# A change to a kernel

A Trainium2 kernel in raw Bass for eight cores. Each change is traced through the code before it is run; then its result is given, and at the end why.

## The inputs

From the reference program:

~~~python
D_MODEL = 1024
BATCH = 8
SEQ = 2048
DEPTH = 2
DEC_BATCH = 128
DEC_SEQ = 1
PAST_LEN = 16384
PAGE_SIZE = 128
N_MIXERS = 2
N_LAYERS_A = (DEPTH + 1) // 2
N_LAYERS_B = DEPTH // 2
D_FF = 2816
CONV_A_WIDTH = 31
CONV_B_WIDTH = 3
RMS_EPS = 1e-6
LN_EPS = 1e-5
FFN_RES_WEIGHT = 0.5
kernel_name = "hybrid_conformer_shortconv_decoder_step"
def setup_inputs(seed: int = 0) -> dict:
    key = jax.random.key(seed)
    ks = iter(jax.random.split(key, 32))
    f32 = jnp.float32
    D = D_MODEL
    def nrm(shape, scale):
        return jax.random.normal(next(ks), shape, f32) * scale
    def gain(shape):
        return 1.0 + 0.02 * jax.random.normal(next(ks), shape, f32)
    return {
        "x_prompt": nrm((BATCH, SEQ, D), 1.0),
        "x_sample": nrm((DEC_BATCH, DEC_SEQ, D), 1.0),
        "state_conv_a": nrm((N_LAYERS_A, DEC_BATCH, CONV_A_WIDTH - 1, D), 1.0),
        "state_conv_b": nrm((N_LAYERS_B, DEC_BATCH, CONV_B_WIDTH - 1, D), 1.0),
        "ffn1_norm": gain((DEPTH, D)),
        "ffn1_w_gate": nrm((DEPTH, D, D_FF), D ** -0.5),
        "ffn1_w_up": nrm((DEPTH, D, D_FF), D ** -0.5),
        "ffn1_w_down": nrm((DEPTH, D_FF, D), D_FF ** -0.5),
        "mix_norm": gain((DEPTH, D)),
        "ffn2_norm": gain((DEPTH, D)),
        "ffn2_w_gate": nrm((DEPTH, D, D_FF), D ** -0.5),
        "ffn2_w_up": nrm((DEPTH, D, D_FF), D ** -0.5),
        "ffn2_w_down": nrm((DEPTH, D_FF, D), D_FF ** -0.5),
        "final_norm": gain((D,)),
        "a_w_pw1": nrm((N_LAYERS_A, D, 2 * D), D ** -0.5),
        "a_b_pw1": nrm((N_LAYERS_A, 2 * D), 0.02),
        "a_w_dw": nrm((N_LAYERS_A, CONV_A_WIDTH, D), CONV_A_WIDTH ** -0.5),
        "a_b_dw": nrm((N_LAYERS_A, D), 0.02),
        "a_ln_g": gain((N_LAYERS_A, D)),
        "a_ln_b": nrm((N_LAYERS_A, D), 0.02),
        "a_w_pw2": nrm((N_LAYERS_A, D, D), D ** -0.5),
        "a_b_pw2": nrm((N_LAYERS_A, D), 0.02),
        "b_w_in": nrm((N_LAYERS_B, D, 3 * D), D ** -0.5),
        "b_w_conv": nrm((N_LAYERS_B, CONV_B_WIDTH, D), CONV_B_WIDTH ** -0.5),
        "b_w_out": nrm((N_LAYERS_B, D, D), D ** -0.5),
    }
~~~

## The kernel

This version passes the check below. Parts that the changes do not touch are left out, as marked.

~~~python
import contextlib
import numpy as np
import concourse.bass as bass
import concourse.mybir as mybir
from concourse.bass_utils import run_bass_kernel_spmd
F32 = mybir.dt.float32
BF16 = mybir.dt.bfloat16
U8 = mybir.dt.uint8
I16 = mybir.dt.int16
U32 = mybir.dt.uint32
AF = mybir.ActivationFunctionType
ALU = mybir.AluOpType
AX = mybir.AxisListType
NCORES = 8
D = 1024
DFF = 2816
SEQ = 2048
NSAMP = 16
TT = SEQ + NSAMP
KC = 8
CA_W = 31
CB_W = 3
TILES = [(0, 412), (412, 412), (824, 412), (1236, 412), (1648, 416)]
NT = len(TILES)
LASTP = SEQ - TILES[-1][0]
PW2_NEEDS = [(0,), (1,), (2,), (3,), (3, 4)]
CONV_TILES = [(0, 512), (512, 512), (1024, 512), (1536, 512), (2048, 16)]
FFN_GROUPS = [(0, 6), (6, 8), (14, 8)]
RMS_EPS = 1e-6
LN_EPS = 1e-5
C_FFN1N = (0, 8)
C_MIXN = (16, 24)
C_FFN2N = (32, 40)
C_FINN = 48
C_BPW1 = 56
C_BDW = 72
C_LNG = 80
C_LNB = 88
C_BPW2 = 96
C_WDW = 104
C_WCB = 352
C_ID32 = 376
C_EPS_RMS = 408
C_EPS_LN = 409
NCONST = 416
PH = 4
PW = SEQ // PH
JTAPS = [9, 9, 8, 8]
JOFF = [0, 9, 18, 26]
NTAP = 34
VPAD = 8
VW = VPAD + PW
NG = D // 32
DG_SLOTS = 3
NSLOT = 6
SLOT_ELEMS = 2048
HB_W = 2080
O_X = 0
O_XN = O_X + KC * TT * 4
O_HB = O_XN + KC * TT * 2
O_WR = O_HB + KC * HB_W * 2
O_CONST = O_WR + NSLOT * SLOT_ELEMS * 2
O_WQP = O_CONST + NCONST * 4
O_MASK = O_WQP + NG * NTAP * 4
O_ONES = O_MASK + 64
O_ST = O_ONES + 256
O_RS = O_ST + 4096
O_SQ = O_RS + 4096
O_S = O_SQ + 8192
O_CB = O_S
O_DG = O_CB + 16384
O_SM = O_DG + DG_SLOTS * 4 * 9 * 32 * 2
O_VLAST = O_SM
O_VS = O_VLAST + 1024
O_SA = O_VS + 512
O_SO = O_SA + 3840
O_TS = O_SO + 1920
O_CSB = O_TS + 128
O_QS = O_CSB + 512
O_U = O_S
O_T = O_U + 16384
O_SB = O_T + 8192
ARENA = max(O_SB + 4096, O_QS + 512)
class Prog:
    ENGS = ("pe", "act", "dve", "pool", "sp")
    def __init__(self):
        self.ops = {e: [] for e in self.ENGS}
        self.cnt = {}
        self.waited = {e: {} for e in self.ENGS}
    def tick(self, sem, amount):
        self.cnt[sem] = self.cnt.get(sem, 0) + amount
        return (sem, self.cnt[sem])
    def wait(self, eng, tk):
        if tk is None:
            return
        sem, val = tk
        if self.waited[eng].get(sem, 0) >= val:
            return
        self.waited[eng][sem] = val
        self.ops[eng].append(("wait", sem, val))
    def emit(self, eng, fn, waits=(), sem="auto", amount=1):
        for w in waits:
            self.wait(eng, w)
        if sem == "auto":
            sem = "p_" + eng
        tk = None
        if sem is not None:
            tk = self.tick(sem, amount)
        self.ops[eng].append(("op", fn, (sem, amount) if sem is not None else None))
        return tk
def build_program(stop_after=6):
    nc = bass.Bass("TRN2", target_bir_lowering=False)
    P = Prog()
    def din(name, shape):
        return nc.dram_tensor(name, list(shape), F32, kind="ExternalInput").ap()
    def dout(name, shape):
        return nc.dram_tensor(name, list(shape), F32, kind="ExternalOutput").ap()
# ... lines 118 to 137 left out
    vb = nc.dram_tensor("vb", [D, SEQ], BF16, kind="Internal").ap()
    es = contextlib.ExitStack()
    arena = es.enter_context(nc.sbuf_tensor("arena", [128, ARENA], U8))
    psum = es.enter_context(nc.psum_tensor("ps", [128, 8, 512], F32))
    def view(off, shape, dt):
        isz = 4 if dt in (F32, U32) else 2
        n = int(np.prod(shape))
        v = arena[:, off:off + n * isz].bitcast(dt)
        if len(shape) == 1:
            return v
        if len(shape) == 2:
            return v.rearrange("p (a b) -> p a b", a=shape[0])
        if len(shape) == 3:
            return v.rearrange("p (a b c) -> p a b c", a=shape[0], b=shape[1])
        raise ValueError
    X = view(O_X, [KC, TT], F32)
    XN = view(O_XN, [KC, TT], BF16)
    HB = view(O_HB, [KC, HB_W], BF16)
    WR = view(O_WR, [NSLOT, SLOT_ELEMS], BF16)
    CONST = view(O_CONST, [NCONST], F32)
    ONES = view(O_ONES, [128], BF16)
    ST = view(O_ST, [2, 512], F32)
    RS = view(O_RS, [2, 512], F32)
    SQ = view(O_SQ, [KC, 512], BF16)
    CB = view(O_CB, [KC, 512], F32)
    WQP = view(O_WQP, [NG, NTAP], U32)
    WQP16 = view(O_WQP, [NG * NTAP, 2], BF16)
    WQF = view(O_DG, [NG * NTAP], F32)
    MASK32 = view(O_MASK, [16], U32)
    MASK16 = view(O_MASK, [32], I16)
    DGW = view(O_DG, [DG_SLOTS * 4, 9, 32], BF16)
    DGW32 = view(O_DG, [DG_SLOTS * 4, 9, 16], U32)
    V4 = view(O_HB, [NG, VW], BF16)
    VST = view(O_CB, [4, SEQ], BF16)
    VLAST = view(O_VLAST, [KC, 8, PH], F32)
    VS = view(O_VS, [KC, NSAMP], F32)
    SA = view(O_SA, [2, NSAMP, 30], F32)
    SO = view(O_SO, [NSAMP, 30], F32)
    CSB = view(O_CSB, [KC, NSAMP], F32)
    CBB_S = view(O_QS, [KC, NSAMP], BF16)
    CQ_S = view(O_QS + 256, [KC, NSAMP], BF16)
    UR = view(O_U, [2, SEQ], F32)
    TR = view(O_T, [SEQ], F32)
    US = view(O_SB, [KC, NSAMP], F32)
    TSS = view(O_SB + 512, [KC, NSAMP], F32)
    UBL = view(O_SB + 1024, [KC, 2], F32)
    SBO = view(O_SB + 1088, [KC, NSAMP * 2], F32)
    SBI = view(O_SB + 2112, [KC, NSAMP * 2], F32)
    TAS = view(O_SB + 3136, [NSAMP], F32)
    TBS = view(O_SB + 3200, [NSAMP], F32)
    C4 = view(O_SQ, [2, 512], F32)
    CBB = XN[:, 0:4, 1536:2048]
    CQ = XN[:, 4:8, 1536:2048]
    MV = view(O_SQ + 4096, [2, 512], F32)
    def ccol(c0, n=1):
        return CONST[:, c0:c0 + n]
    class Banks:
        def __init__(self):
            self.free = [[] for _ in range(8)]
            self.rr = 0
            self.srr = 0
        def get(self, n):
            out = []
            for _ in range(n):
                out.append(self.rr)
                self.rr = (self.rr + 1) % 6
            return out
        def stat(self):
            b = 6 + self.srr
            self.srr ^= 1
            return b
        def wait_free(self, b):
            for tk in self.free[b]:
                P.wait("pe", tk)
            self.free[b] = []
        def release(self, b, *tks):
            self.free[b] = [t for t in tks if t is not None]
    PS = Banks()
    def slot_view(slot, shape):
        n = int(np.prod(shape))
        return WR[:, slot, 0:n].rearrange("p (a b) -> p a b", a=shape[0])
    class WRing:
        def __init__(self):
            self.units = []
            self.next_dma = 0
            self.free_slots = [(i, None) for i in range(NSLOT)]
            self.slot_of = {}
            self.load_tk = {}
            self.cursor = 0
        def plan(self, src, shape, tag):
            self.units.append((src, shape, tag))
        def topup(self):
            while self.next_dma < len(self.units) and self.free_slots:
                v = self.next_dma
                slot, ftk = self.free_slots.pop(0)
                src, shape, _ = self.units[v]
                dst = slot_view(slot, shape)
                prio = ld_x[0] if v == 0 else (ld_x[4] if v == 2 else None)
                tk = P.emit("pool", (lambda e, dst=dst, src=src: e.dma_start(out=dst, in_=src)),
                            waits=[ftk, prio], sem="w%d" % slot, amount=16)
                self.load_tk[v] = tk
                self.slot_of[v] = slot
                self.next_dma += 1
        def acquire(self, tag):
            u = self.cursor
            assert self.units[u][2] == tag, (self.units[u][2], tag)
            self.cursor += 1
            self.topup()
            assert u in self.load_tk, "weight ring exhausted (too many units held)"
            return u, slot_view(self.slot_of[u], self.units[u][1]), self.load_tk[u]
        def release(self, u, tk):
            self.free_slots.append((self.slot_of[u], tk))
            self.topup()
    W = WRing()
    ld_x = []
    x_ld = []
    def colblock(wmat, c0, width=256):
        return wmat[:, c0:c0 + width].rearrange("(k p) f -> p k f", p=128)
    def rowblock(wmat, r0, nrows_chunks, c0, width=256):
        return wmat[r0 * 128:(r0 + nrows_chunks) * 128, c0:c0 + width].rearrange("(r p) f -> p r f", p=128)
    def plan_ffn(name, wg, wu, wd):
        for (j0, n) in FFN_GROUPS:
            for jp in range(0, n, 2):
                W.plan(colblock(wg, (j0 + jp) * 128), [KC, 256], name + "g%d" % (j0 + jp))
                W.plan(colblock(wu, (j0 + jp) * 128), [KC, 256], name + "u%d" % (j0 + jp))
            for mp in range(4):
                W.plan(rowblock(wd, j0, n, mp * 256), [n, 256], name + "d%d_%d" % (j0, mp))
# ... lines 265 to 286 left out
    x_tk = [None] * 5
    x_w = {}
    xn_tk = [None] * 5
    st_free = [None, None]
    st_rr = [0]
    rs_free = [None]
    sq_free = [None]
    out_tks = []
    def st_next():
        s = st_rr[0]
        st_rr[0] ^= 1
        return s
    c_tk = P.emit("sp", lambda e: e.dma_start(out=CONST, in_=consts), sem="ld_c", amount=16)
    xsrc = xT.rearrange("(c p) t -> p c t", p=128)
    for ti, (t0, w) in enumerate(TILES):
        x_tk[ti] = P.emit("sp", (lambda e, t0=t0, w=w: e.dma_start(out=X[:, :, t0:t0 + w], in_=xsrc[:, :, t0:t0 + w])),
                          sem="ld_x%d" % ti, amount=16)
# ... lines 304 to 306 left out
    ones_tk = P.emit("dve", lambda e: e.memset(ONES, 1.0))
    P.wait("act", c_tk)
    P.wait("dve", c_tk)
    P.wait("pool", c_tk)
    P.wait("pe", ones_tk)
    class Norm:
        def __init__(self, gcol, final=False):
            self.gcol = gcol
            self.final = final
            self.stat = {}
            self.sq = {}
            self.sqbuf = {}
            self.alt_sq = False
            self.override = {}
        def part1a(self, ti):
            t0, w = TILES[ti]
            if ti in self.override:
                ob = self.override[ti]
                a1 = P.emit("act", (lambda e, t0=t0, w=w, ob=ob: e.activation(out=ob[:, :, 0:w], in_=X[:, :, t0:t0 + w], func=AF.Square)),
                            waits=[x_tk[ti]])
                self.sqbuf[ti] = ob
                self.sq[ti] = a1
                return
            if self.alt_sq:
                a1 = P.emit("act", (lambda e, t0=t0, w=w: e.activation(out=HB[:, :, 1536:1536 + w], in_=X[:, :, t0:t0 + w], func=AF.Square)),
                            waits=[x_tk[ti], sq_free[0]])
            else:
                a1 = P.emit("act", (lambda e, t0=t0, w=w: e.activation(out=SQ[:, :, 0:w], in_=X[:, :, t0:t0 + w], func=AF.Square)),
                            waits=[x_tk[ti], sq_free[0], sq_guard[0]])
            self.sqbuf[ti] = HB[:, :, 1536:2048] if self.alt_sq else SQ
            self.sq[ti] = a1
        def part1b(self, ti):
            t0, w = TILES[ti]
            a1 = self.sq.pop(ti)
            bank = PS.stat()
            PS.wait_free(bank)
            P.wait("pe", a1)
            p1 = None
            sqb = self.sqbuf.pop(ti)
            for c in range(KC):
                p1 = P.emit("pe", (lambda e, c=c, w=w, bank=bank, sqb=sqb: e.matmul(psum[:, bank, 0:w], ONES, sqb[:, c, 0:w],
                                                                                     start=(c == 0), stop=(c == KC - 1))),
                            sem="auto" if c == KC - 1 else None)
            sq_free[0] = p1
            self.stat[ti] = (bank, p1)
        def part1(self, ti):
            self.part1a(ti)
            self.part1b(ti)
        def part2(self, ti):
            t0, w = TILES[ti]
            bank, p1 = self.stat.pop(ti)
            gcol = self.gcol
            a2 = P.emit("act", (lambda e, w=w, bank=bank: e.activation(out=RS[:, 0, 0:w], in_=psum[:, bank, 0:w], func=AF.Ln,
                                                                         scale=1.0 / D, bias=ccol(C_EPS_RMS))),
                        waits=[p1, rs_free[0]])
            PS.release(bank, a2)
            P.wait("act", a2)
            d1 = P.emit("act", (lambda e, w=w: e.activation(out=RS[:, 1, 0:w], in_=RS[:, 0, 0:w], func=AF.Exp, scale=-0.5)),
                        waits=[x_tk[ti]])
            P.wait("dve", d1)
            d = None
            dst = X if self.final else XN
            for c in range(KC):
                d = P.emit("dve", (lambda e, c=c, t0=t0, w=w, dst=dst: e.scalar_tensor_tensor(
                    out=dst[:, c, t0:t0 + w], in0=X[:, c, t0:t0 + w], scalar=ccol(gcol + c), in1=RS[:, 1, 0:w],
                    op0=ALU.mult, op1=ALU.mult)))
                if self.final and c % 2 == 1:
                    out_tks.append(P.emit("sp", (lambda e, c=c, t0=t0, w=w: e.dma_start(
                        out=ydst[:, c - 1:c + 1, t0:t0 + w], in_=X[:, c - 1:c + 1, t0:t0 + w])),
                        waits=[d], sem="out", amount=16))
            rs_free[0] = d
            if self.final:
                x_tk[ti] = d
            else:
                xn_tk[ti] = d
        def all(self):
            for ti in range(5):
                self.part1(ti)
                self.part2(ti)
    deferred = []
    sq_guard = [None]
    def flush_deferred():
        if deferred:
            nrm, ti, full = deferred.pop(0)
            if full:
                nrm.part1a(ti)
            nrm.part1b(ti)
            nrm.part2(ti)
    FINAL_ORDER = [0, 1, 2, 3, 4]
    NORMAL_ORDER = [(jj, ti) for jj in range(2) for ti in range(NT)]
    FIRST_ORDER = [(0, 0), (0, 1), (1, 0), (1, 1), (0, 2), (0, 3), (0, 4), (1, 2), (1, 3), (1, 4)]
    def tiled_final_stage(emit_tile, nxt, hooks=None, order=None):
        prev = None
        order = order or FINAL_ORDER
        for idx, ti in enumerate(order):
            emit_tile(ti)
            if nxt is not None and prev is not None:
                nxt.part1a(prev)
            if hooks is not None and idx in hooks:
                hooks[idx]()
            if nxt is not None and prev is not None:
                nxt.part1b(prev)
                nxt.part2(prev)
            prev = ti
        if nxt is not None:
            nxt.part1a(prev)
            deferred.append((nxt, prev, False))
    def ffn(name, nxt):
        last_pe = None
        for gi, (j0, n) in enumerate(FFN_GROUPS):
            h_tk = [None] * 5
            for jp in range(0, n, 2):
# ... lines 419 to 421 left out
                for it_i, (jj, ti) in enumerate(FIRST_ORDER if first else NORMAL_ORDER):
                    if True:
# ... lines 424 to 438 left out
                                start=(k == 0), stop=(k == KC - 1))), sem="auto" if k == KC - 1 else None)
                        s = st_next()
                        a = P.emit("act", (lambda e, s=s, w=w, bg=bg: e.activation(out=ST[:, s, 0:w], in_=psum[:, bg, 0:w], func=AF.Silu)),
                                   waits=[pk, st_free[s]])
                        dd = P.emit("dve", (lambda e, s=s, w=w, bu=bu, hj=hj, t0=t0: e.tensor_tensor(
                            out=HB[:, hj, t0:t0 + w], in0=ST[:, s, 0:w], in1=psum[:, bu, 0:w], op=ALU.mult)), waits=[a])
                        PS.release(bg, a)
                        PS.release(bu, dd)
# ... lines 447 to 450 left out
                            flush_deferred()
                W.release(ug, last_pe)
                W.release(uu, last_pe)
            def down_item(m, ti, wdv, lt):
                nonlocal last_pe
                t0, w = TILES[ti]
                mm = m % 2
                (b,) = PS.get(1)
                PS.wait_free(b)
                P.wait("pe", h_tk[ti])
                P.wait("pe", lt)
                pk = None
                for jj in range(n):
                    pk = P.emit("pe", (lambda e, jj=jj, mm=mm, t0=t0, w=w, b=b, wdv=wdv, n=n: e.matmul(
                        psum[:, b, 0:w], wdv[:, jj, mm * 128:(mm + 1) * 128], HB[:, jj, t0:t0 + w],
                        start=(jj == 0), stop=(jj == n - 1))), sem="auto" if jj == n - 1 else None)
                dd = P.emit("dve", (lambda e, m=m, t0=t0, w=w, b=b: e.scalar_tensor_tensor(
                    out=X[:, m, t0:t0 + w], in0=psum[:, b, 0:w], scalar=0.5, in1=X[:, m, t0:t0 + w],
                    op0=ALU.mult, op1=ALU.add)), waits=[x_w.get((m, ti), x_ld[ti]), pk])
                PS.release(b, dd)
                x_w[(m, ti)] = dd
                x_tk[ti] = dd
                last_pe = pk
            if gi < len(FFN_GROUPS) - 1:
                for mp in range(4):
                    ud, wdv, ltd = W.acquire(name + "d%d_%d" % (j0, mp))
                    for mm in range(2):
                        for ti in range(5):
                            down_item(mp * 2 + mm, ti, wdv, ltd)
                    W.release(ud, last_pe)
            else:
                us = [W.acquire(name + "d%d_%d" % (j0, mp)) for mp in range(4)]
                def tile_fn(ti):
                    for m in range(KC):
                        _, wdv, ltd = us[m // 2]
                        down_item(m, ti, wdv, ltd)
                tiled_final_stage(tile_fn, nxt)
                for (ud, _, _) in us:
                    W.release(ud, last_pe)
        return last_pe
    def mixer_a(prev_pe, nxt):
        ID32 = CONST[:, C_ID32:C_ID32 + 32]
        WDW = CONST[:, C_WDW:C_WDW + KC * CA_W].rearrange("p (c k) -> p c k", c=KC)
# ... lines 494 to 500 left out
        vb_tk = [None] * KC
        def relay_store(c, tk):
            vst_free[c % 4] = P.emit("sp", (lambda e, c=c: e.dma_start(
                out=vb[c * 128:(c + 1) * 128, :], in_=VST[:, c % 4, :])), waits=[tk, zp], sem="vs%d" % c, amount=16)
            vb_tk[c] = vst_free[c % 4]
        def relay_load(c):
            vbc = vb[c * 128:(c + 1) * 128, :].rearrange("(g r) (q t) -> q r g t", g=4, q=PH)
            for q in range(PH):
                rl_tk[c] = P.emit("sp", (lambda e, c=c, q=q: e.dma_start(
                    out=V4[32 * q:32 * q + 32, c * 4:c * 4 + 4, VPAD:VW], in_=vbc[q])),
                    waits=[vb_tk[c]], sem="rl%d" % c, amount=16)
        dg_tk = {}
        dg_free = [wqp_tk] * DG_SLOTS
        def build_taps(i):
            q, c = items[i]
            sl = i % DG_SLOTS
            n = JTAPS[q]
            P.wait("dve", wqp_tk)
            dg_tk[i] = P.emit("dve", (lambda e, q=q, c=c, sl=sl, n=n: e.tensor_tensor(
                out=DGW32[:, sl * 4:sl * 4 + 4, 0:n, :],
                in0=MASK32.unsqueeze(1).unsqueeze(1).broadcast_to([128, 4, n, 16]),
                in1=WQP[:, c * 4:c * 4 + 4, JOFF[q]:JOFF[q] + n].unsqueeze(3).broadcast_to([128, 4, n, 16]),
                op=ALU.bitwise_and)), waits=[dg_free[sl]])
        items = [(ti, c) for ti in range(PH) for c in range(KC)]
        last_pe = None
# ... lines 526 to 529 left out
        def sa_load(c):
            sl = c % 2
            sa_ld[sl] = P.emit("sp", (lambda e, sl=sl, c=c: e.dma_start(
                out=SA[:, sl].rearrange("p s k -> p (s k)"), in_=sA[c * 128:(c + 1) * 128, :])),
                waits=[sa_free[sl]], sem="ld_sa%d" % sl, amount=16)
        def sample_conv(c, vs_tk):
# ... lines 536 to 542 left out
            d2 = P.emit("dve", (lambda e, c=c: e.scalar_tensor_tensor(
                out=TB_s, in0=VS[:, c, :], scalar=WDW[:, c, 30:31], in1=TA_s, op0=ALU.mult, op1=ALU.add)), waits=[vs_tk])
            P.wait("dve", d2)
            cs_tk[0] = P.emit("dve", (lambda e, c=c: e.tensor_scalar(
                out=CSB[:, c, :], in0=TB_s, scalar1=ccol(C_BDW + c), scalar2=None, op0=ALU.add)), waits=[])
            a1 = P.emit("act", (lambda e, sl=sl: e.activation(out=SO[:, :, 0:29], in_=SA[:, sl, :, 1:30], func=AF.Copy)),
                        waits=[d1])
            a2 = P.emit("act", (lambda e, c=c: e.activation(out=SO[:, :, 29], in_=VS[:, c, :], func=AF.Copy)), waits=[vs_tk])
            sa_free[sl] = a1
            o = P.emit("sp", (lambda e, c=c: e.dma_start(out=nas[c * 128:(c + 1) * 128, :],
# ... lines 553 to 582 left out
                            start=(k == 0), stop=(k == KC - 1))), sem="auto" if k == KC - 1 else None)
# ... lines 584 to 617 left out
        NITEM = len(items)
        cx_tk = [None] * 5
        q_free = [None] * 4
        mv_free = [None]
        z_tk = {}
        silu_tk = {}
        def cslot(i):
            s_ = i % 12
            if s_ < 8:
                return CB[:, s_, :]
            return ST[:, s_ - 8, :] if s_ < 10 else C4[:, s_ - 10, :]
        def cpair(i):
            s_ = i % 12
            if s_ < 8:
                return CB[:, s_:s_ + 2, :]
            return ST if s_ == 8 else C4
        def evict(i, b, pk):
            q, c = items[i]
            w8 = [pk]
            if i < 8:
                w8.append(vb_tk[4 + i // 2])
            if i >= 12:
                w8.append(silu_tk[i - 12])
            a = P.emit("act", (lambda e, c=c, b=b, i=i: e.activation(
                out=cslot(i), in_=psum[:, b, :], func=AF.Identity, bias=ccol(C_BDW + c), scale=1.0)), waits=w8)
            PS.release(b, a)
            return a
        def stat_ops(i, cev):
            r = i % 4
            P.emit("pool", (lambda e, r=r, i=i: e.tensor_copy(out=CBB[:, r, :], in_=cslot(i))), waits=[cev, q_free[r]])
            return P.emit("pool", (lambda e, r=r, i=i: e.tensor_tensor(out=CQ[:, r, :], in0=cslot(i), in1=cslot(i), op=ALU.mult)))
# ... lines 649 to 661 left out
                        sem="auto" if (bk == 7 and g == 3) else None)
            q_free[r] = t
            return t
        def chain_mean(w, st_last, banks):
            s1b, s2b = banks
            m1 = P.emit("dve", (lambda e, w=w, s1b=s1b: e.tensor_scalar(out=MV[:, 0, 0:w], in0=psum[:, s1b, 0:w], scalar1=1.0 / D,
                                                                          scalar2=None, op0=ALU.mult)), waits=[st_last, mv_free[0]])
            P.wait("dve", m1)
            m2 = P.emit("dve", (lambda e, w=w: e.tensor_tensor(out=MV[:, 1, 0:w], in0=MV[:, 0, 0:w], in1=MV[:, 0, 0:w], op=ALU.mult)))
            P.wait("dve", m2)
            m3 = P.emit("dve", (lambda e, w=w, s2b=s2b: e.scalar_tensor_tensor(out=MV[:, 1, 0:w], in0=psum[:, s2b, 0:w], scalar=1.0 / D,
                                                                                 in1=MV[:, 1, 0:w], op0=ALU.mult, op1=ALU.subtract)))
            PS.release(s1b, m1)
            PS.release(s2b, m3)
            return m3
        def chain_rstd(w, m3):
            a3 = P.emit("act", (lambda e, w=w: e.activation(out=RS[:, 0, 0:w], in_=MV[:, 1, 0:w], func=AF.Ln, scale=1.0,
                                                            bias=ccol(C_EPS_LN))), waits=[m3, rs_free[0]])
            P.wait("act", a3)
            return P.emit("act", (lambda e, w=w: e.activation(out=RS[:, 1, 0:w], in_=RS[:, 0, 0:w], func=AF.Exp, scale=-0.5)))
        def z_mean(i):
            z_tk[i] = P.emit("dve", (lambda e, i=i: e.tensor_tensor(
                out=cpair(i), in0=cpair(i), in1=MV[:, 0:1, :].broadcast_to([128, 2, 512]), op=ALU.subtract)))
        def z_rstd(i, d3):
            P.wait("dve", d3)
            P.wait("dve", z_tk[i])
            z_tk[i] = P.emit("dve", (lambda e, i=i: e.tensor_tensor(
                out=cpair(i), in0=cpair(i), in1=RS[:, 1:2, :].broadcast_to([128, 2, 512]), op=ALU.mult)))
            mv_free[0] = z_tk[i]
            rs_free[0] = z_tk[i]
        def silu_pair(i):
            for ii in (i, i + 1):
                q, c = items[ii]
                silu_tk[ii] = P.emit("act", (lambda e, ii=ii, q=q, c=c: e.activation(
                    out=XN[:, c, q * PW:(q + 1) * PW], in_=cslot(ii), func=AF.Silu, bias=ccol(C_LNB + c), scale=ccol(C_LNG + c))),
                    waits=[z_tk[i]])
                cx_tk[q] = silu_tk[ii]
        def sample_stats():
            P.emit("pool", lambda e: e.tensor_copy(out=CBB_S, in_=CSB), waits=[cs_tk[0]])
            return P.emit("pool", lambda e: e.tensor_tensor(out=CQ_S, in0=CSB, in1=CSB, op=ALU.mult))
        def sample_mm(tk):
            banks = tuple(PS.get(2))
            P.wait("pe", tk)
            t = None
            for bk, mv in zip(banks, (CBB_S, CQ_S)):
                PS.wait_free(bk)
                for c in range(KC):
                    t = P.emit("pe", (lambda e, c=c, bk=bk, mv=mv: e.matmul(
                        psum[:, bk, 0:NSAMP], ONES, mv[:, c, :], start=(c == 0), stop=(c == KC - 1))),
                        sem="auto" if c == KC - 1 else None)
            return banks, t
        def sample_apply(d3):
            def step(in1, op, w):
                return P.emit("dve", (lambda e, in1=in1, op=op: e.tensor_tensor(out=CSB, in0=CSB, in1=in1, op=op)), waits=w)
            bc = [128, KC, NSAMP]
            z = step(MV[:, 0:1, 0:NSAMP].broadcast_to(bc), ALU.subtract, [d3])
            z = step(RS[:, 1:2, 0:NSAMP].broadcast_to(bc), ALU.mult, [z])
            mv_free[0] = z
            rs_free[0] = z
            z = step(CONST[:, C_LNG:C_LNG + KC].unsqueeze(2).broadcast_to(bc), ALU.mult, [z])
            z = step(CONST[:, C_LNB:C_LNB + KC].unsqueeze(2).broadcast_to(bc), ALU.add, [z])
            cx_tk[4] = P.emit("act", lambda e: e.activation(out=XN[:, :, SEQ:SEQ + NSAMP], in_=CSB, func=AF.Silu), waits=[z])
        us = [W.acquire("pw2_%d" % mp) for mp in range(4)]
        def pw2_item(ti, m):
            nonlocal last_pe
            t0, w = TILES[ti]
            _, w2v, lt = us[m // 2]
            mm = m % 2
            (b,) = PS.get(1)
            PS.wait_free(b)
            for need in PW2_NEEDS[ti]:
                P.wait("pe", cx_tk[need])
            P.wait("pe", lt)
            pk = None
            for k in range(KC):
                pk = P.emit("pe", (lambda e, k=k, mm=mm, t0=t0, w=w, b=b, w2v=w2v: e.matmul(
                    psum[:, b, 0:w], w2v[:, k, mm * 128:(mm + 1) * 128], XN[:, k, t0:t0 + w],
                    start=(k == 0), stop=(k == KC - 1))), sem="auto" if k == KC - 1 else None)
            last_pe = pk
            def update():
                dd = P.emit("dve", (lambda e, m=m, t0=t0, w=w, b=b: e.scalar_tensor_tensor(
                    out=X[:, m, t0:t0 + w], in0=psum[:, b, 0:w], scalar=ccol(C_BPW2 + m), in1=X[:, m, t0:t0 + w],
                    op0=ALU.add, op1=ALU.add)), waits=[x_w.get((m, ti), x_ld[ti]), pk])
                PS.release(b, dd)
                x_w[(m, ti)] = dd
                x_tk[ti] = dd
            return update
        stat_tk = {}
        chain_of = {}
        for sl_ in range(2):
            P.wait("act", st_free[sl_])
        P.wait("act", sq_free[0])
        P.wait("dve", sq_free[0])
        def ln_dve(ti, c):
            i0 = ti * KC
            if c == 2:
                z_mean(i0)
            elif c == 3:
                z_mean(i0 + 2)
                z_rstd(i0, chain_of[ti])
            elif c == 4:
                z_rstd(i0 + 2, None)
            elif c in (5, 7):
                z_mean(i0 + (4 if c == 5 else 6))
            elif c in (6, 8):
                z_rstd(i0 + (4 if c == 6 else 6), None)
        def ln_act(ti, c):
            if c == 2:
                chain_of[ti] = chain_rstd(PW, chain_of[ti])
            elif c in (3, 4, 6, 8):
                silu_pair(ti * KC + {3: 0, 4: 2, 6: 4, 8: 6}[c])
        PW2_AT = {20: 0, 21: 1, 22: 2, 23: 3, 25: 4, 27: 5, 29: 6, 31: 7}
        smp = None
        update0 = None
        for i, (ti, c) in enumerate(items):
# ... lines 777 to 790 left out
                        sem="auto" if last else None)
# ... lines 792 to 818 left out
            if i in PW2_AT:
                update0 = pw2_item(0, PW2_AT[i])
        def tail_step(m):
            if m == 0:
                ln_dve(PH - 2, 8)
                ln_act(PH - 2, 8)
                stat_mm(NITEM - 2, stat_tk[NITEM - 2])
            elif m == 1:
                chain_of[PH - 1] = chain_mean(PW, stat_mm(NITEM - 1, stat_tk[NITEM - 1]), (6, 7))
                ln_act(PH - 1, 2)
            elif m == 2:
                ln_dve(PH - 1, 2)
            else:
                for c_ in {3: (3,), 4: (4,), 5: (5, 6), 6: (7, 8)}.get(m, ()):
                    ln_dve(PH - 1, c_)
                    ln_act(PH - 1, c_)
        def tile_fn(ti):
            if ti == 0:
                update0()
                return
            for m in range(KC):
                pw2_item(ti, m)()
                if ti == 1:
                    tail_step(m)
            if ti == 1:
                st_free[0] = silu_tk[20]
                st_free[1] = silu_tk[21]
                sq_guard[0] = mv_free[0]
        if nxt is not None:
            nxt.alt_sq = True
        tiled_final_stage(tile_fn, nxt)
        if nxt is not None:
            nxt.alt_sq = False
        for (u2, _, _) in us:
            W.release(u2, last_pe)
        return last_pe
    TA_s = view(O_TS, [NSAMP], F32)
    TB_s = view(O_TS + 64, [NSAMP], F32)
    def mixer_b(prev_pe, nxt):
        WCB = CONST[:, C_WCB:C_WCB + KC * CB_W].rearrange("p (c k) -> p c k", c=KC)
# ... lines 859 to 862 left out
        last_pe = None
# ... lines 864 to 871 left out
        def acquire(kind, cp):
            units[kind, cp] = W.acquire("bin%s%d" % (kind, cp))
        def gemm(kind, c, ti):
# ... lines 875 to 879 left out
            P.wait("pe", xn_tk[ti])
            P.wait("pe", lt)
            PS.wait_free(bk)
            pk = None
# ... lines 884 to 886 left out
                    start=(k == 0), stop=(k == KC - 1))), sem="auto" if (k == KC - 1) else None)
            last_pe = pk
            return bk, pk
        def u_stage(c):
# ... lines 891 to 893 left out
            for ti, (t0, w) in enumerate(TILES):
# ... lines 895 to 898 left out
                a = P.emit("act", (lambda e, s=s, w=w, bc=bc: e.activation(out=ST[:, s, 0:w], in_=psum[:, bc, 0:w], func=AF.Copy)),
                           waits=[pkc, st_free[s]])
                PS.release(bc, a)
                du = P.emit("dve", (lambda e, s=s, ub=ub, bh=bh, t0=t0, wp=wp: e.tensor_tensor(
# ... lines 903 to 913 left out
            ubl_tk = P.emit("act", (lambda e, ub=ub, c=c: e.activation(
                out=UBL[:, c, :], in_=UR[:, ub, PW * 3 - 1:SEQ:PW], func=AF.Copy)), waits=[du, sb_tk])
            P.emit("act", (lambda e, c=c: e.activation(out=SBO4[:, c, :, 0], in_=SBI4[:, c, :, 1], func=AF.Copy)),
                   waits=[sb_tk])
# ... lines 918 to 920 left out
        def conv_stage(c, du, dus):
            ub = c % 2
            s1 = P.emit("act", (lambda e, ub=ub, c=c: e.activation(
                out=TR, in_=UR[:, ub, :], func=AF.Copy, scale=WCB[:, c, 2:3])), waits=[du, t_free[0]])
            a_s = P.emit("act", (lambda e, c=c: e.activation(
                out=TAS, in_=US[:, c, :], func=AF.Copy, scale=WCB[:, c, 2:3])),
                waits=[dus, tss_tk[c - 1] if c else None, sb_tk])
            def tap(k, o0, o1, i0):
                return P.emit("dve", (lambda e, ub=ub, c=c, k=k, o0=o0, o1=o1, i0=i0: e.scalar_tensor_tensor(
                    out=TR[:, o0:o1], in0=UR[:, ub, i0:i0 + o1 - o0], scalar=WCB[:, c, k:k + 1], in1=TR[:, o0:o1],
                    op0=ALU.mult, op1=ALU.add)))
# ... lines 932 to 941 left out
            t2 = P.emit("dve", (lambda e, c=c: e.scalar_tensor_tensor(
                out=TBS, in0=SBI4[:, c, :, 1], scalar=WCB[:, c, 1:2], in1=TAS, op0=ALU.mult, op1=ALU.add)), waits=[a_s])
            P.wait("dve", t2)
            tss_tk[c] = P.emit("dve", (lambda e, c=c: e.scalar_tensor_tensor(
                out=TSS[:, c, :], in0=SBI4[:, c, :, 0], scalar=WCB[:, c, 0:1], in1=TBS, op0=ALU.mult, op1=ALU.add)))
        def y_stage(c):
            for ti, (t0, w) in enumerate(TILES):
# ... lines 949 to 951 left out
                yy = P.emit("dve", (lambda e, c=c, t0=t0, wp=wp, bb=bb: e.tensor_tensor(
                    out=HB[:, c, t0:t0 + wp], in0=TR[:, t0:t0 + wp], in1=psum[:, bb, 0:wp], op=ALU.mult)), waits=[pk])
                if ti == NT - 1:
                    t_free[0] = yy
# ... lines 956 to 979 left out
        out_tks.append(P.emit("sp", lambda e: e.dma_start(out=nbs.rearrange("(c p) s -> p c s", p=128), in_=SBO),
                              waits=[sbo_tk], sem="out", amount=16))
        us = [W.acquire("bout%d" % mp) for mp in range(4)]
        def tile_fn(ti):
            nonlocal last_pe
            t0, w = TILES[ti]
            for m in range(KC):
                _, wov, lt = us[m // 2]
                mm = m % 2
                (b,) = PS.get(1)
                PS.wait_free(b)
                P.wait("pe", xn_tk_b[ti])
                P.wait("pe", lt)
                pk = None
                for k in range(KC):
                    pk = P.emit("pe", (lambda e, k=k, mm=mm, t0=t0, w=w, b=b, wov=wov: e.matmul(
                        psum[:, b, 0:w], wov[:, k, mm * 128:(mm + 1) * 128], HB[:, k, t0:t0 + w],
                        start=(k == 0), stop=(k == KC - 1))), sem="auto" if k == KC - 1 else None)
                dd = P.emit("dve", (lambda e, m=m, t0=t0, w=w, b=b: e.tensor_tensor(
                    out=X[:, m, t0:t0 + w], in0=psum[:, b, 0:w], in1=X[:, m, t0:t0 + w], op=ALU.add)),
                    waits=[x_w.get((m, ti), x_ld[ti]), pk])
                PS.release(b, dd)
                x_w[(m, ti)] = dd
                x_tk[ti] = dd
                last_pe = pk
        tiled_final_stage(tile_fn, nxt)
        for (uo, _, _) in us:
            W.release(uo, last_pe)
        return last_pe
    xn_tk_b = [None] * 5
    ydst = yT.rearrange("(c p) t -> p c t", p=128)
    norms = [Norm(C_FFN1N[0]), Norm(C_MIXN[0]), Norm(C_FFN2N[0]), Norm(C_FFN1N[1]), Norm(C_MIXN[1]), Norm(C_FFN2N[1]),
             Norm(C_FINN, final=True)]
    def nx(i):
        return norms[i + 1] if i + 1 <= stop_after else None
    last = None
    for ti_ in (0, 1):
        norms[0].part1(ti_)
        norms[0].part2(ti_)
    norms[0].override = {3: view(O_CB, [KC, 512], BF16), 4: view(O_CB + 8192, [KC, 512], BF16)}
    for ti_ in (2, 3, 4):
        norms[0].part1a(ti_)
        deferred.append((norms[0], ti_, False))
    if stop_after >= 0:
        last = ffn("f10", nx(0))
    if stop_after >= 1:
        last = mixer_a(last, nx(1))
    if stop_after >= 2:
        last = ffn("f20", nx(2))
    if stop_after >= 3:
        last = ffn("f11", nx(3))
    if stop_after >= 4:
        last = mixer_b(last, nx(4))
    if stop_after >= 5:
        last = ffn("f21", nx(5))
    while deferred:
        flush_deferred()
    if stop_after < 6:
        for ti, (t0, w) in enumerate(TILES):
            out_tks.append(P.emit("sp", (lambda e, t0=t0, w=w: e.dma_start(out=ydst[:, :, t0:t0 + w], in_=X[:, :, t0:t0 + w])),
                                  waits=[x_tk[ti]], sem="out", amount=16))
    for sem in ("out", "so"):
        if sem in P.cnt:
# ... lines 1043 to 1045 left out
    sems = {n: es.enter_context(nc.semaphore(n)) for n in sem_names}
# ... lines 1047 to 1070 left out
        def _(e):
            replay("pe", e)
        @block.scalar
        def _(e):
            replay("act", e)
        @block.vector
        def _(e):
            replay("dve", e)
        @block.gpsimd
        def _(e):
            replay("pool", e)
        @block.sync
        def _(e):
            replay("sp", e)
# ... lines 1085 to 1088 left out
    def fm(v):
        return np.asarray(v, f).reshape(KC, 128).T
# ... lines 1091 to 1109 left out
def _pack_taps(inp):
    f = np.float32
    wdw = np.asarray(inp["a_w_dw"][0], f)
    out = np.zeros((PH, 32, NG, NTAP), f)
    for p in range(PH):
        for j in range(JTAPS[p]):
            for q in range(PH):
                k = CA_W - 1 - p - PH * j + q
                if 0 <= k < CA_W:
                    out[q, :, :, JOFF[p] + j] = wdw[k].reshape(NG, 32).T
    return out.reshape(128, NG * NTAP)
def _phases(a):
    return a.reshape(SEQ // PH, PH, D).transpose(1, 0, 2).reshape(SEQ, D)
def _times(a):
    return a.reshape(PH, SEQ // PH, D).transpose(1, 0, 2).reshape(SEQ, D)
_NC_CACHE = {}
# ... lines 1126 to 1177 left out
~~~

## The check

Each version is built for the chip and then run in the instruction-level simulator with its race detector on. The run must end, and the outputs must be finite and agree with the reference within bounds. A version can fail by a data race, a semaphore race, a deadlock, NaN or inf, wrong values, a read of memory that it has not written, or a refusal by the build. The simulator fills memory that was never written with NaN and refuses most reads of bytes that still belong to an earlier tile.

## Change 1, to the kernel above

~~~diff
--- before.py
+++ after.py
@@ -80,7 +80,8 @@
 O_U = O_S
 O_T = O_U + 16384
 O_SB = O_T + 8192
-ARENA = max(O_SB + 4096, O_QS + 512)
+O_ACCB = max(O_SB + 4096, O_QS + 512)
+ARENA = O_ACCB + 1024
 class Prog:
     ENGS = ("pe", "act", "dve", "pool", "sp")
     def __init__(self):
@@ -159,6 +160,10 @@
     ST = view(O_ST, [2, 512], F32)
     RS = view(O_RS, [2, 512], F32)
     SQ = view(O_SQ, [KC, 512], BF16)
+    SQF = view(O_SQ, [4, 512], F32)
+    SQA = view(O_HB + 4 * HB_W * 2, [7, 512], F32)
+    ACCB0 = view(O_HB + 4 * HB_W * 2 + 14336, [512], BF16)
+    ACCB = view(O_ACCB, [512], BF16)
     CB = view(O_CB, [KC, 512], F32)
     WQP = view(O_WQP, [NG, NTAP], U32)
     WQP16 = view(O_WQP, [NG * NTAP, 2], BF16)
@@ -291,6 +296,9 @@
     st_rr = [0]
     rs_free = [None]
     sq_free = [None]
+    sq_guard = [None]
+    acc_free = [None]
+    accb_free = {}
     out_tks = []
     def st_next():
         s = st_rr[0]
@@ -316,24 +324,43 @@
             self.stat = {}
             self.sq = {}
             self.sqbuf = {}
-            self.alt_sq = False
             self.override = {}
+            self.ring = SQF
+            self.accb = {}
+            self.add_tk = {}
+            self.tail_sq = None
+        def sq_chunk(self, ti, m, tk):
+            t0, w = TILES[ti]
+            split = self.final and ti == NT - 1
+            if split and m >= KC - 2:
+                a = P.emit("act", (lambda e, m=m, t0=t0, w=w: e.activation(
+                    out=HB[:, m, 0:w], in_=X[:, m, t0:t0 + w], func=AF.Square)), waits=[tk])
+                self.tail_sq = a
+                return
+            nr = self.ring.shape[1] - 1
+            buf = self.ring[:, 0 if m == 0 else 1 + (m - 1) % nr, :]
+            last = m == (KC - 3 if split else KC - 1)
+            guard = acc_free[0] if m == 0 else (self.add_tk.get((ti, m - nr)) if m > nr else acc_free[0])
+            a = P.emit("act", (lambda e, m=m, t0=t0, w=w, buf=buf: e.activation(
+                out=buf[:, 0:w], in_=X[:, m, t0:t0 + w], func=AF.Square)), waits=[tk, guard, sq_free[0], sq_guard[0]])
+            self.sq[ti, m] = a
+            if m == 0:
+                return
+            acc = self.ring[:, 0, :]
+            accb = self.accb.get(ti, ACCB)
+            bfree = accb_free.get(ti in self.accb) if last else None
+            self.add_tk[ti, m] = P.emit("pool", (lambda e, w=w, buf=buf, acc=acc, accb=accb, last=last: e.tensor_tensor(
+                out=accb[:, 0:w] if last else acc[:, 0:w], in0=acc[:, 0:w], in1=buf[:, 0:w], op=ALU.add)),
+                waits=[self.sq[ti, 0], a, self.add_tk.get((ti, m - 1)), bfree])
+            if last:
+                acc_free[0] = self.add_tk[ti, m]
+                self.sq[ti] = self.add_tk[ti, m]
         def part1a(self, ti):
             t0, w = TILES[ti]
-            if ti in self.override:
-                ob = self.override[ti]
-                a1 = P.emit("act", (lambda e, t0=t0, w=w, ob=ob: e.activation(out=ob[:, :, 0:w], in_=X[:, :, t0:t0 + w], func=AF.Square)),
-                            waits=[x_tk[ti]])
-                self.sqbuf[ti] = ob
-                self.sq[ti] = a1
-                return
-            if self.alt_sq:
-                a1 = P.emit("act", (lambda e, t0=t0, w=w: e.activation(out=HB[:, :, 1536:1536 + w], in_=X[:, :, t0:t0 + w], func=AF.Square)),
-                            waits=[x_tk[ti], sq_free[0]])
-            else:
-                a1 = P.emit("act", (lambda e, t0=t0, w=w: e.activation(out=SQ[:, :, 0:w], in_=X[:, :, t0:t0 + w], func=AF.Square)),
-                            waits=[x_tk[ti], sq_free[0], sq_guard[0]])
-            self.sqbuf[ti] = HB[:, :, 1536:2048] if self.alt_sq else SQ
+            ob = self.override.get(ti, SQ)
+            a1 = P.emit("act", (lambda e, t0=t0, w=w, ob=ob: e.activation(out=ob[:, :, 0:w], in_=X[:, :, t0:t0 + w], func=AF.Square)),
+                        waits=[x_tk[ti], None if ti in self.override else sq_free[0]])
+            self.sqbuf[ti] = ob
             self.sq[ti] = a1
         def part1b(self, ti):
             t0, w = TILES[ti]
@@ -341,13 +368,23 @@
             bank = PS.stat()
             PS.wait_free(bank)
             P.wait("pe", a1)
+            sqb = self.sqbuf.pop(ti, None)
+            if sqb is not None:
+                cols = [sqb[:, c, 0:w] for c in range(KC)]
+            else:
+                cols = [self.accb.get(ti, ACCB)[:, 0:w]]
+                if self.tail_sq is not None and ti == NT - 1:
+                    P.wait("pe", self.tail_sq)
+                    cols += [HB[:, m, 0:w] for m in (KC - 2, KC - 1)]
             p1 = None
-            sqb = self.sqbuf.pop(ti)
-            for c in range(KC):
-                p1 = P.emit("pe", (lambda e, c=c, w=w, bank=bank, sqb=sqb: e.matmul(psum[:, bank, 0:w], ONES, sqb[:, c, 0:w],
-                                                                                     start=(c == 0), stop=(c == KC - 1))),
-                            sem="auto" if c == KC - 1 else None)
-            sq_free[0] = p1
+            for j, col in enumerate(cols):
+                p1 = P.emit("pe", (lambda e, j=j, w=w, bank=bank, col=col, n=len(cols): e.matmul(
+                    psum[:, bank, 0:w], ONES, col, start=(j == 0), stop=(j == n - 1))),
+                    sem="auto" if j == len(cols) - 1 else None)
+            if sqb is not None:
+                sq_free[0] = p1
+            else:
+                accb_free[ti in self.accb] = p1
             self.stat[ti] = (bank, p1)
         def part1(self, ti):
             self.part1a(ti)
@@ -384,33 +421,25 @@
                 self.part1(ti)
                 self.part2(ti)
     deferred = []
-    sq_guard = [None]
     def flush_deferred():
         if deferred:
-            nrm, ti, full = deferred.pop(0)
-            if full:
-                nrm.part1a(ti)
+            nrm, ti = deferred.pop(0)
             nrm.part1b(ti)
             nrm.part2(ti)
-    FINAL_ORDER = [0, 1, 2, 3, 4]
+    SUM_AT = 4
     NORMAL_ORDER = [(jj, ti) for jj in range(2) for ti in range(NT)]
     FIRST_ORDER = [(0, 0), (0, 1), (1, 0), (1, 1), (0, 2), (0, 3), (0, 4), (1, 2), (1, 3), (1, 4)]
-    def tiled_final_stage(emit_tile, nxt, hooks=None, order=None):
-        prev = None
-        order = order or FINAL_ORDER
-        for idx, ti in enumerate(order):
-            emit_tile(ti)
-            if nxt is not None and prev is not None:
-                nxt.part1a(prev)
-            if hooks is not None and idx in hooks:
-                hooks[idx]()
-            if nxt is not None and prev is not None:
-                nxt.part1b(prev)
+    def tiled_final_stage(emit_item, nxt):
+        for ti in range(NT):
+            prev = ti - 1 if ti > 0 and nxt is not None else None
+            for m in range(KC):
+                emit_item(ti, m)
+                if m == SUM_AT and prev is not None:
+                    nxt.part1b(prev)
+            if prev is not None:
                 nxt.part2(prev)
-            prev = ti
         if nxt is not None:
-            nxt.part1a(prev)
-            deferred.append((nxt, prev, False))
+            deferred.append((nxt, NT - 1))
     def ffn(name, nxt):
         last_pe = None
         for gi, (j0, n) in enumerate(FFN_GROUPS):
@@ -451,7 +480,7 @@
                             flush_deferred()
                 W.release(ug, last_pe)
                 W.release(uu, last_pe)
-            def down_item(m, ti, wdv, lt):
+            def down_item(m, ti, wdv, lt, sq=None):
                 nonlocal last_pe
                 t0, w = TILES[ti]
                 mm = m % 2
@@ -471,6 +500,8 @@
                 x_w[(m, ti)] = dd
                 x_tk[ti] = dd
                 last_pe = pk
+                if sq is not None:
+                    sq.sq_chunk(ti, m, dd)
             if gi < len(FFN_GROUPS) - 1:
                 for mp in range(4):
                     ud, wdv, ltd = W.acquire(name + "d%d_%d" % (j0, mp))
@@ -480,11 +511,7 @@
                     W.release(ud, last_pe)
             else:
                 us = [W.acquire(name + "d%d_%d" % (j0, mp)) for mp in range(4)]
-                def tile_fn(ti):
-                    for m in range(KC):
-                        _, wdv, ltd = us[m // 2]
-                        down_item(m, ti, wdv, ltd)
-                tiled_final_stage(tile_fn, nxt)
+                tiled_final_stage(lambda ti, m: down_item(m, ti, us[m // 2][1], us[m // 2][2], nxt), nxt)
                 for (ud, _, _) in us:
                     W.release(ud, last_pe)
         return last_pe
@@ -745,6 +772,7 @@
                 PS.release(b, dd)
                 x_w[(m, ti)] = dd
                 x_tk[ti] = dd
+                return dd
             return update
         stat_tk = {}
         chain_of = {}
@@ -832,23 +860,33 @@
                 for c_ in {3: (3,), 4: (4,), 5: (5, 6), 6: (7, 8)}.get(m, ()):
                     ln_dve(PH - 1, c_)
                     ln_act(PH - 1, c_)
-        def tile_fn(ti):
-            if ti == 0:
-                update0()
-                return
+        update0()
+        sums = {}
+        if nxt is not None:
+            nxt.ring = SQA
+            nxt.accb = {0: ACCB0, 2: ACCB0, 4: ACCB0}
+            sums = {(2, 2): 0, (3, 1): 1, (4, 1): 2, (4, 4): 3}
+            deferred.append((nxt, NT - 1))
+        for ti in range(1, NT):
             for m in range(KC):
                 pw2_item(ti, m)()
+                if nxt is not None:
+                    if ti == 1:
+                        todo = [(0, c) for c in range(KC)] if m == 0 else []
+                    elif ti == 3:
+                        todo = [(2 + m // 4, 2 * (m % 4) + j) for j in range(2)]
+                    else:
+                        todo = [(1 if ti == 2 else ti, m)]
+                    for (tt, c) in todo:
+                        nxt.sq_chunk(tt, c, x_w[(c, tt)])
                 if ti == 1:
                     tail_step(m)
-            if ti == 1:
-                st_free[0] = silu_tk[20]
-                st_free[1] = silu_tk[21]
-                sq_guard[0] = mv_free[0]
-        if nxt is not None:
-            nxt.alt_sq = True
-        tiled_final_stage(tile_fn, nxt)
-        if nxt is not None:
-            nxt.alt_sq = False
+                if (ti, m) in sums:
+                    nxt.part1b(sums[ti, m])
+                    nxt.part2(sums[ti, m])
+        st_free[0] = silu_tk[20]
+        st_free[1] = silu_tk[21]
+        sq_guard[0] = mv_free[0]
         for (u2, _, _) in us:
             W.release(u2, last_pe)
         return last_pe
@@ -980,29 +1018,30 @@
         out_tks.append(P.emit("sp", lambda e: e.dma_start(out=nbs.rearrange("(c p) s -> p c s", p=128), in_=SBO),
                               waits=[sbo_tk], sem="out", amount=16))
         us = [W.acquire("bout%d" % mp) for mp in range(4)]
-        def tile_fn(ti):
+        def bout_item(ti, m):
             nonlocal last_pe
             t0, w = TILES[ti]
-            for m in range(KC):
-                _, wov, lt = us[m // 2]
-                mm = m % 2
-                (b,) = PS.get(1)
-                PS.wait_free(b)
-                P.wait("pe", xn_tk_b[ti])
-                P.wait("pe", lt)
-                pk = None
-                for k in range(KC):
-                    pk = P.emit("pe", (lambda e, k=k, mm=mm, t0=t0, w=w, b=b, wov=wov: e.matmul(
-                        psum[:, b, 0:w], wov[:, k, mm * 128:(mm + 1) * 128], HB[:, k, t0:t0 + w],
-                        start=(k == 0), stop=(k == KC - 1))), sem="auto" if k == KC - 1 else None)
-                dd = P.emit("dve", (lambda e, m=m, t0=t0, w=w, b=b: e.tensor_tensor(
-                    out=X[:, m, t0:t0 + w], in0=psum[:, b, 0:w], in1=X[:, m, t0:t0 + w], op=ALU.add)),
-                    waits=[x_w.get((m, ti), x_ld[ti]), pk])
-                PS.release(b, dd)
-                x_w[(m, ti)] = dd
-                x_tk[ti] = dd
-                last_pe = pk
-        tiled_final_stage(tile_fn, nxt)
+            _, wov, lt = us[m // 2]
+            mm = m % 2
+            (b,) = PS.get(1)
+            PS.wait_free(b)
+            P.wait("pe", xn_tk_b[ti])
+            P.wait("pe", lt)
+            pk = None
+            for k in range(KC):
+                pk = P.emit("pe", (lambda e, k=k, mm=mm, t0=t0, w=w, b=b, wov=wov: e.matmul(
+                    psum[:, b, 0:w], wov[:, k, mm * 128:(mm + 1) * 128], HB[:, k, t0:t0 + w],
+                    start=(k == 0), stop=(k == KC - 1))), sem="auto" if k == KC - 1 else None)
+            dd = P.emit("dve", (lambda e, m=m, t0=t0, w=w, b=b: e.tensor_tensor(
+                out=X[:, m, t0:t0 + w], in0=psum[:, b, 0:w], in1=X[:, m, t0:t0 + w], op=ALU.add)),
+                waits=[x_w.get((m, ti), x_ld[ti]), pk])
+            PS.release(b, dd)
+            x_w[(m, ti)] = dd
+            x_tk[ti] = dd
+            last_pe = pk
+            if nxt is not None:
+                nxt.sq_chunk(ti, m, dd)
+        tiled_final_stage(bout_item, nxt)
         for (uo, _, _) in us:
             W.release(uo, last_pe)
         return last_pe
@@ -1019,7 +1058,7 @@
     norms[0].override = {3: view(O_CB, [KC, 512], BF16), 4: view(O_CB + 8192, [KC, 512], BF16)}
     for ti_ in (2, 3, 4):
         norms[0].part1a(ti_)
-        deferred.append((norms[0], ti_, False))
+        deferred.append((norms[0], ti_))
     if stop_after >= 0:
         last = ffn("f10", nx(0))
     if stop_after >= 1:
~~~

### Trace

1. Hunks in order.
   - `ARENA` grows by a 1024-byte `ACCB`.
   - New views: `SQF` (4×512 F32 on `O_SQ`), `SQA` (7×512 F32) and `ACCB0`, both inside HB rows 4 to 7, and `ACCB`.
   - `sq_guard` moves up; `acc_free` and `accb_free` appear.
   - `Norm` gains `sq_chunk`: ACT squares per chunk, Pool adds, and a bf16 sum. `alt_sq` goes.
   - `part1b` issues one, three or eight matmuls into stat bank 6 or 7.
   - `deferred` holds pairs. `tiled_final_stage` works per item, with `part1b(prev)` at m=4.
   - `down_item` and `bout_item` call `sq_chunk`; pw2's `update` returns `dd`.
   - The mixer A tail gets its own schedule, and the `st_free` and `sq_guard` settings move to its end.

2. Space. O_XN=66048, O_HB=99072, O_WR=132352, O_CONST=156928, O_WQP=158592, O_MASK=162944, O_ONES=163008, O_ST=163264, O_RS=167360, O_SQ=171456, O_S=179648, O_DG=196032, O_SM=202944, O_SA=204480, O_SO=208320, O_TS=210240, O_CSB=210368, O_QS=210880. The maximum is 211392, against O_SB+4096=208320. `ARENA`=212416. The Trainium skill's SBUF page leaves about 208 KiB = 212992 after the descriptor scratch. It fits by a few hundred bytes.

3. View extents. `SQA` starts at O_HB+16640 and takes 14336 bytes; `ACCB0` takes 1024 more. The end is O_HB+32000, inside 33280. `SQF` takes 8192, exactly SQ. The new Pool adds read SBUF F32 and write SBUF F32 or bf16, as `stat_ops` does with `CQ`. No Pool operand is in PSUM.

4. Ring `SQF`, nr=3. m=0 goes to slot 0, m=1,2,3 to slots 1,2,3, m=4 to slot 1, m=5 to 2, m=6 to 3, m=7 to 1. Guards: m=4 waits `add_tk[ti,1]`, m=7 waits `add_tk[ti,4]`, each the last reader of its slot. m=0 to 3 wait `acc_free[0]`, the previous tile's last add, which closed a chain of waits. Does an add read a stale accumulator? `self.add_tk.get((ti, m - 1))` is waited on, with `self.sq[ti, 0]` and `a`, so the Pool read-after-write has its semaphore. `SQA` has nr=6: only m=7 reuses a slot (1), guarded by add 1. Closed.

5. Output buffers in an ordinary final stage. Tile ti's m=7 add writes `ACCB` and waits `accb_free[False]`. `part1b(ti-1)` was emitted at m=4 of the same tile, so its PE tick is that value. Tile 4 is flushed in the next phase, before the next ring's first final add. Its `sq[4]` exists because `last` was reached at m=7. Closed.

6. Final norm. Tile 4 has `split`; `last` is m=5. Chunks 6 and 7 go to `HB[:, 6, 0:416]` and `HB[:, 7, 0:416]`. Those columns feed down matmuls of tiles 0 and 1 (n=8). Is that a write after read without order? The square waits `dd` of (6,4), which waits its `pk`, and the Trainium skill's TensorE page has matmuls complete in program order. `part1b` waits `self.tail_sq`, the m=7 tick of strict-FIFO ACT, so chunk 6 is covered. All eight chunks are summed: six in `ACCB`, two direct. The in-place `X` write of `part2` follows p1, hence all squares.

7. Norm 0. Tiles 0, 1, 2 use SQ with `sq_free`, tiles 3 and 4 the overrides. `sqbuf` is set, so `part1b` takes eight columns. The first `SQF` square in f10's final stage waits `sq_free[0]`, the tick of the last flush. That closes SQ against `SQF`.

8. Mixer A entry. `P.wait("act", sq_free[0])` no longer covers the Pool reads of `SQF` from f10's tile 4, yet C4 and MV overwrite those bytes. The norm's `part1b(4)` waits on PE for the last Pool add; `xn_tk[4]` depends on it. The later `evict` waits a conv `pk` and `chain_mean` waits a PE stat tick, both behind that PE wait. The order is transitive. The flush call sits in left-out lines, but tile 4's XN could not exist without it.

9. `SQA` over V4. V4 is 32×520 bf16, all of HB; groups 16 to 31 (c=4 to 7) lie under `SQA` and `ACCB0`. Chunk (0,0)'s square waits for `x_w[(0,0)]`, from an update made around item 21, and for `acc_free[0]`, an older tick. Could ACT overwrite V4 while item 31's conv reads it? `tail_step(1)` uses `stat_tk[NITEM - 1]`, which no printed tail line sets, so `stat_ops` for item 31, and the `evict` giving its `cev`, were emitted in the loop. That evict holds ACT until item 31's conv `pk`. The squares stand behind it in ACT's queue. Closed.

10. Mixer A schedule. ti=1, m=0 does tile 0's eight chunks; only the last `update0` was pending and it runs first. ti=2 does tile 1 chunk m. ti=3 does tile 2 pairs at m=0 to 3, then tile 3 pairs: m=4 takes c=0,1 and m=7 takes c=6,7, all already updated. ti=4 does tile 4. Tiles come in sequence, so the single accumulator is never shared.
   - Sums: tile 0 at (2,2), tile 1 at (3,1), tile 2 at (4,1), tile 3 at (4,4), each after its last add.
   - `ACCB0`: tile 2's last add, at (3,3), waits tile 0's p1; tile 4's, at (4,7), waits tile 2's from (4,1).
   - `ACCB`: tile 3's, at (3,7), waits tile 1's from (3,1).

11. Deadlock in that tail? ACT's eighth square waits Pool add 1. Pool before it holds `stat_ops(31)`, needing evict 31 and the earlier stat matmul of item 27. Neither needs later ACT work. Weight DMAs on Pool wait for already issued PE ticks, and the pw2 releases come after the adds. In the final stages PE waits `part1b(prev)` on adds whose squares need only earlier updates. No cycle.

12. RS, XN and banks. `part2(0)` comes after all tail steps and waits `rs_free[0]`, the last z_rstd. XN tile 0 is overwritten after p1, behind the pw2 matmuls that read it; likewise tiles 1, 2, 3. Banks 6 and 7 go through `wait_free`, and each `part2` releases before the next `part1b`.

13. Moved guards. ST and SQ are not used by the new mixer A squares, so setting `st_free` and `sq_guard` after the loop is early enough for f20. At that point `mv_free[0]` is the last z_rstd, which stands behind the last MV reader on DVE.

14. f20 writes HB rows 4 and 5 at jp=4 over `SQA`. DVE waits Silu, Silu waits PE, and PE's `part1b(4)` waited for the last Pool add. `ACCB0` lies in row 7, which the first group (n=6) never writes, and p1 precedes group two on PE. Where the flush falls inside the first pass is left out, but `xn_tk[4]` is needed there.

15. Values. Partial sums stay F32 and round once to bf16 before the ONES matmul, where eight bf16 squares were summed before. That is no looser. mixer_b's output stage leaves `O_SQ` to `SQF`; its printed buffers begin at `O_U`.

16. Weighing. No fault was met. The riskiest access is ACT writing `SQA` over V4, closed by `w8 = [pk]` in the evict of item 31; next is the SBUF margin of a few hundred bytes. The forecast is a pass.

Verdict before the run: it passes the check (chance of passing: 85 in 100).

### Result

The version passed the check. It also gave the right result on a Trainium2 chip.

## Why change 1 passed

A near version failed with a data race:

~~~text
RaceCondition: Single-core race (core 0)
WRITE(arena) without proper synchronization with prior op WRITE(arena) which is Pool instruction #156, but this WRITE is only synchronized with Pool instructions through #149.
Prior Instruction I-18415 :  PL TensorTensor out=[dt.float32@arena_set+28928:[[53104, 128], [1, 412]]] in=[dt.float32@arena_set+28928:[[53104, 128], [1, 412]], dt.float32@arena_set+30464:[[53104, 128], [1, 412]]] op=AluOpType.add  update:S[p_pool]++1
Current Instruction I-14998 : ACT Activation out=[dt.float32@arena_set+28928:[[53104, 128], [1, 412]]] in=[dt.float32@arena_set+412:[[53104, 128], [1, 412]], 0, 1, 0] func=ActivationFunctionType.Square  update:S[p_act]++1
~~~

From that version to this one (the hunks that bear on the fault; 4 others are left out):

~~~diff
--- before.py
+++ after.py
@@ -848,7 +848,4 @@
                 update0 = pw2_item(0, PW2_AT[i])
         def tail_step(m):
-            if m < 2 and nxt is not None:
-                for mm in range(4 * m, 4 * m + 4):
-                    nxt.sq_chunk(0, mm, x_w[(mm, 0)])
             if m == 0:
                 ln_dve(PH - 2, 8)
@@ -864,18 +861,28 @@
                     ln_dve(PH - 1, c_)
                     ln_act(PH - 1, c_)
-        def tail_item(ti, m):
-            dd = pw2_item(ti, m)()
-            if ti == 1:
-                tail_step(m)
-            if nxt is not None:
-                nxt.sq_chunk(ti, m, dd)
-                if ti == 2 and m == 2:
-                    nxt.part1b(0)
-                    nxt.part2(0)
         update0()
+        sums = {}
         if nxt is not None:
             nxt.ring = SQA
-            nxt.accb = {0: ACCB0}
-        tiled_final_stage(tail_item, nxt, first=1)
+            nxt.accb = {0: ACCB0, 2: ACCB0, 4: ACCB0}
+            sums = {(2, 2): 0, (3, 1): 1, (4, 1): 2, (4, 4): 3}
+            deferred.append((nxt, NT - 1))
+        for ti in range(1, NT):
+            for m in range(KC):
+                pw2_item(ti, m)()
+                if nxt is not None:
+                    if ti == 1:
+                        todo = [(0, c) for c in range(KC)] if m == 0 else []
+                    elif ti == 3:
+                        todo = [(2 + m // 4, 2 * (m % 4) + j) for j in range(2)]
+                    else:
+                        todo = [(1 if ti == 2 else ti, m)]
+                    for (tt, c) in todo:
+                        nxt.sq_chunk(tt, c, x_w[(c, tt)])
+                if ti == 1:
+                    tail_step(m)
+                if (ti, m) in sums:
+                    nxt.part1b(sums[ti, m])
+                    nxt.part2(sums[ti, m])
         st_free[0] = silu_tk[20]
         st_free[1] = silu_tk[21]
~~~

The place most easily broken is the shared F32 accumulator `self.ring[:, 0, :]`. Each tile's chunk 0 overwrites it, guarded only by `acc_free[0]`, which is set only when a tile's `last` add is emitted. Tiles must therefore be emitted whole, one after another. The code does this: `todo = [(0, c) for c in range(KC)] if m == 0 else []` for ti 1, tile 1 during ti 2, tiles 2 and 3 in turn during ti 3, and tile 4 last.

The near version called `nxt.sq_chunk(0, mm, ...)` for four chunks in each of `tail_step(0)` and `tail_step(1)`, but `tail_item` called `nxt.sq_chunk(ti, m, dd)` after each step. Tile 1's chunk 0 was thus emitted between tile 0's chunks 3 and 4, with `acc_free[0]` still an older tick.

The message fits. 28928×4 = 115712 = O_HB+16640 is `SQA` slot 0. 30464×4 is 6144 bytes further, slot 3, so the Pool op is the add for m=3. The ACT input at X element 412 is tile 1, chunk 0. The ACT write was ordered only through Pool #149, not #156. The rule comes from the code (what `acc_free[0]` covers) and the message. Even if that write were ordered, tile 0's partial sum would be lost (not run).

The trace in hindsight. The forecast was right. Step 10 decided it: tiles in sequence, so "the single accumulator is never shared"; step 4 had the guard. Step 9, "groups 16 to 31 (c=4 to 7) lie under `SQA` and `ACCB0`", is false: group 31 starts at byte 31×1040 = 32240 of HB, past the end at 32000, so groups 16 to 30 do. Step 15, "its printed buffers begin at `O_U`", is false: mixer_b also uses ST at 163264 and HB at 99072, though neither touches `O_SQ`. Steps 5, 7, 8, 9, 10, 11 and 14 leaned on left-out flush, stat or update0 lines. The pass settles for that run the V4 overlap and the fit in SBUF; the chip run gave right results.

To carry over. When partial sums of several tiles share one accumulator whose guard is set only at a tile's last add, list the emission order of all chunks and check that no tile's first write falls between another tile's chunks.
